# Sharing the upper-half weight conversion between ScalarE and GpSimd in the start-up phase

A Trainium2 kernel in raw Bass, reviewed for correctness before it was run.

## The reference

~~~python
import jax, jax.numpy as jnp
from jax import lax
import numpy as np
D_MODEL = 1024
BATCH = 1
SEQ = 2048
DEPTH = 1
DEC_BATCH = 8
DEC_SEQ = 4
PAST_LEN = 16384
PAGE_SIZE = 128
D_MIX = D_MODEL
GROUP_W = D_MIX // 4
N_HEADS = 4
HEAD_K = GROUP_W // N_HEADS
HEAD_V = GROUP_W // N_HEADS
GLA_RANK = 16
GATE_NORM = 16.0
CONV_W = 3
POOL_WINDOWS = (2, 4, 8, 16)
POOL_GROUP = GROUP_W // len(POOL_WINDOWS)
POOL_BUF = max(POOL_WINDOWS) - 1
N_META = 16
CHUNK = 16
EPS = 1e-6
COLS = (('a_q', GROUP_W), ('a_k', GROUP_W), ('a_v', GROUP_W), ('a_lr', GLA_RANK), ('a_z', GROUP_W),
        ('b_b', GROUP_W), ('b_c', GROUP_W), ('b_v', GROUP_W), ('b_z', GROUP_W),
        ('c_q', GROUP_W), ('c_f', GROUP_W), ('c_i', GROUP_W), ('c_z', GROUP_W),
        ('d_v', GROUP_W), ('d_z', GROUP_W))
D_IN = sum(w for _, w in COLS)
kernel_name = 'hymba_gla_conv_hgrn2_pool_step'
F32 = jnp.float32
def _split_cols(p):
    out = {}
    off = 0
    for name, w in COLS:
        out[name] = p[..., off:off + w]
        off += w
    return out
def _rmsnorm(x, g):
    xf = x.astype(F32)
    y = xf * lax.rsqrt(jnp.mean(xf * xf, axis=-1, keepdims=True) + EPS)
    return (y * g.astype(F32)).astype(x.dtype)
def _head_rmsnorm(o, g):
    bsz, T, H, Dh = o.shape
    of = o.astype(F32)
    y = of * lax.rsqrt(jnp.mean(of * of, axis=-1, keepdims=True) + EPS)
    return (y.reshape(bsz, T, H * Dh) * g.astype(F32)).astype(o.dtype)
def _lower_bounds(gamma):
    p = jax.nn.softmax(gamma.astype(F32), axis=0)
    c = jnp.cumsum(p, axis=0)
    return c - c[0:1]
def _chunked_gated_linear(q, k, v, log_a, s0):
    bsz, T, H, DK = q.shape
    DV = v.shape[-1]
    C = min(CHUNK, T)
    n = -(-T // C)
    pad = n * C - T
    def blocks(a):
        a = jnp.pad(a.astype(F32), ((0, 0), (0, pad), (0, 0), (0, 0)))
        return a.reshape(bsz, n, C, H, a.shape[-1]).transpose(1, 0, 3, 2, 4)
    causal = jnp.tril(jnp.ones((C, C), dtype=bool))[None, None, :, :, None]
    def step(S, blk):
        qc, kc, vc, gc = blk
        b = jnp.cumsum(gc, axis=2)
        decay = jnp.exp(jnp.where(causal, b[:, :, :, None, :] - b[:, :, None, :, :], -jnp.inf))
        scores = jnp.einsum('bhtd,bhsd,bhtsd->bhts', qc, kc, decay)
        o = (jnp.einsum('bhts,bhsv->bhtv', scores, vc)
             + jnp.einsum('bhtd,bhdv->bhtv', qc * jnp.exp(b), S))
        b_last = b[:, :, -1, :]
        S = (jnp.exp(b_last)[..., None] * S
             + jnp.einsum('bhsd,bhsv->bhdv', kc * jnp.exp(b_last[:, :, None, :] - b), vc))
        return S, o
    S, o = lax.scan(step, s0.astype(F32), (blocks(q), blocks(k), blocks(v), blocks(log_a)))
    o = o.transpose(1, 0, 3, 2, 4).reshape(bsz, n * C, H, DV)[:, :T]
    return o.astype(v.dtype), S.astype(s0.dtype)
def _layer(x, l, s_gla, s_conv, s_hgrn, s_pool, pos0, lb,
           norm_pre, norm_post, w_in, gla_w_a2, gla_b_a, gla_norm, conv_w,
           hgrn_norm, pool_w, pool_scale, w_out):
    bsz, T, _ = x.shape
    dt = x.dtype
    h = _rmsnorm(x, norm_pre[l])
    c = _split_cols(h @ w_in[l])
    def heads(a):
        return a.reshape(bsz, T, N_HEADS, -1)
    q_a = c['a_q'] * HEAD_K ** -0.5
    log_a = jax.nn.log_sigmoid((c['a_lr'] @ gla_w_a2[l] + gla_b_a[l]).astype(F32)) / GATE_NORM
    o_a, s_gla_new = _chunked_gated_linear(heads(q_a), heads(c['a_k']), heads(c['a_v']), heads(log_a), s_gla)
    o_a = (_head_rmsnorm(o_a, gla_norm[l]) * jax.nn.silu(c['a_z'])).astype(dt)
    u_b = c['b_c'] * c['b_v']
    ext_b = jnp.concatenate([s_conv.astype(u_b.dtype), u_b], axis=1)
    conv = sum(ext_b[:, j:j + T] * conv_w[l, j] for j in range(CONV_W))
    o_b = (c['b_b'] * conv * jax.nn.silu(c['b_z'])).astype(dt)
    s_conv_new = ext_b[:, T:]
    fx = c['c_f'].astype(F32)
    lb_l = lb[l]
    log_f = jnp.logaddexp(jnp.log(lb_l), jnp.log1p(-lb_l) + jax.nn.log_sigmoid(fx))
    k_c = (1.0 - lb_l) * jax.nn.sigmoid(-fx)
    q_c = jax.nn.silu(c['c_q']) * HEAD_K ** -0.5
    o_c, s_hgrn_new = _chunked_gated_linear(heads(q_c), heads(k_c), heads(c['c_i']), heads(log_f), s_hgrn)
    o_c = (_head_rmsnorm(o_c, hgrn_norm[l]) * jax.nn.silu(c['c_z'])).astype(dt)
    u_d = c['d_v']
    ext_d = jnp.concatenate([s_pool.astype(u_d.dtype), u_d], axis=1)
    cs = jnp.pad(jnp.cumsum(ext_d.astype(F32), axis=1), ((0, 0), (1, 0), (0, 0)))
    pos = pos0 + jnp.arange(T)
    hi = POOL_BUF + 1
    groups = []
    for g, w in enumerate(POOL_WINDOWS):
        sl = slice(g * POOL_GROUP, (g + 1) * POOL_GROUP)
        win = cs[:, hi:hi + T, sl] - cs[:, hi - w:hi - w + T, sl]
        cnt = jnp.minimum(pos + 1, w).astype(F32)[None, :, None]
        groups.append(win / cnt - u_d[..., sl].astype(F32))
    pooled = jnp.stack(groups, axis=2)
    o_d = jnp.einsum('btgc,gcd->btgd', pooled, pool_w[l].astype(F32)).reshape(bsz, T, GROUP_W)
    o_d = (o_d * pool_scale[l] * jax.nn.silu(c['d_z'])).astype(dt)
    s_pool_new = ext_d[:, T:]
    mix = jnp.concatenate([o_a, o_b, o_c, o_d], axis=-1)
    x = x + _rmsnorm(mix @ w_out[l], norm_post[l])
    return x, s_gla_new, s_conv_new, s_hgrn_new, s_pool_new
def setup_inputs(seed: int = 0) -> dict:
    key = jax.random.key(seed)
    ks = jax.random.split(key, 19)
    def nrm(k, shape, scale):
        return jax.random.normal(k, shape, jnp.float32) * scale
    return {
        'x_prompt': nrm(ks[0], (BATCH, SEQ, D_MODEL), 1.0),
        'x_sample': nrm(ks[1], (DEC_BATCH, DEC_SEQ, D_MODEL), 1.0),
        'state_gla': nrm(ks[2], (DEPTH, DEC_BATCH, N_HEADS, HEAD_K, HEAD_V), 0.5),
        'state_conv': nrm(ks[3], (DEPTH, DEC_BATCH, CONV_W - 1, GROUP_W), 1.0),
        'state_hgrn': nrm(ks[4], (DEPTH, DEC_BATCH, N_HEADS, HEAD_K, HEAD_V), 0.5),
        'state_pool': nrm(ks[5], (DEPTH, DEC_BATCH, POOL_BUF, GROUP_W), 1.0),
        'meta_tokens': nrm(ks[6], (N_META, D_MODEL), 1.0),
        'norm_pre': 1.0 + nrm(ks[7], (DEPTH, D_MODEL), 0.1),
        'norm_post': 1.0 + nrm(ks[8], (DEPTH, D_MODEL), 0.1),
        'w_in': nrm(ks[9], (DEPTH, D_MODEL, D_IN), D_MODEL ** -0.5),
        'gla_w_a2': nrm(ks[10], (DEPTH, GLA_RANK, GROUP_W), GLA_RANK ** -0.5),
        'gla_b_a': nrm(ks[11], (DEPTH, GROUP_W), 0.1),
        'gla_norm': 1.0 + nrm(ks[12], (DEPTH, GROUP_W), 0.1),
        'conv_w': nrm(ks[13], (DEPTH, CONV_W, GROUP_W), CONV_W ** -0.5),
        'hgrn_gamma': nrm(ks[14], (DEPTH, GROUP_W), 1.0),
        'hgrn_norm': 1.0 + nrm(ks[15], (DEPTH, GROUP_W), 0.1),
        'pool_w': nrm(ks[16], (DEPTH, len(POOL_WINDOWS), POOL_GROUP, POOL_GROUP), POOL_GROUP ** -0.5),
        'pool_scale': 1.0 + nrm(ks[17], (DEPTH, GROUP_W), 0.1),
        'w_out': nrm(ks[18], (DEPTH, D_MIX, D_MODEL), D_MIX ** -0.5),
    }
def reference(x_prompt, x_sample, state_gla, state_conv, state_hgrn, state_pool,
              meta_tokens, norm_pre, norm_post, w_in, gla_w_a2, gla_b_a, gla_norm,
              conv_w, hgrn_gamma, hgrn_norm, pool_w, pool_scale, w_out):
    lb = _lower_bounds(hgrn_gamma)
    weights = (norm_pre, norm_post, w_in, gla_w_a2, gla_b_a, gla_norm, conv_w,
               hgrn_norm, pool_w, pool_scale, w_out)
    bp = x_prompt.shape[0]
    dt = x_prompt.dtype
    meta = jnp.broadcast_to(meta_tokens.astype(dt)[None], (bp, N_META, D_MODEL))
    hp = jnp.concatenate([meta, x_prompt], axis=1)
    hs = x_sample
    z_rec = jnp.zeros((bp, N_HEADS, HEAD_K, HEAD_V), dt)
    z_conv = jnp.zeros((bp, CONV_W - 1, GROUP_W), dt)
    z_pool = jnp.zeros((bp, POOL_BUF, GROUP_W), dt)
    pg, pc, ph, pp = [], [], [], []
    sg, sc, sh, sp = [], [], [], []
    for l in range(DEPTH):
        hp, a, b, c, d = _layer(hp, l, z_rec, z_conv, z_rec, z_pool, 0, lb, *weights)
        pg.append(a); pc.append(b); ph.append(c); pp.append(d)
        hs, a, b, c, d = _layer(hs, l, state_gla[l], state_conv[l], state_hgrn[l], state_pool[l],
                                PAST_LEN, lb, *weights)
        sg.append(a); sc.append(b); sh.append(c); sp.append(d)
    y_prompt = hp[:, N_META:]
    return (y_prompt, hs, jnp.stack(pg), jnp.stack(pc), jnp.stack(ph), jnp.stack(pp),
            jnp.stack(sg), jnp.stack(sc), jnp.stack(sh), jnp.stack(sp))
_drawn_inputs = setup_inputs
def setup_inputs(seed=0):
    import zlib
    import numpy as np
    out = dict(_drawn_inputs(seed))
    spreads = {}
    factors = {}
    for name, (base, spread) in spreads.items():
        noise = np.random.default_rng([zlib.crc32(name.encode()), seed]).standard_normal(out[name].shape)
        drawn = base * np.exp(spread * noise) if base else spread * noise
        out[name] = __import__('jax').numpy.asarray(drawn.astype(out[name].dtype))
    for name, factor in factors.items():
        out[name] = (out[name] * factor).astype(out[name].dtype)
    return out
~~~

## The kernel before

This version passed the check below.

Parts that the change does not touch are left out, as marked.

~~~python
from contextlib import ExitStack
import concourse.bass as bass
from concourse import mybir
F32 = mybir.dt.float32
F16 = mybir.dt.float16
BF16 = mybir.dt.bfloat16
U8 = mybir.dt.uint8
ACT = mybir.ActivationFunctionType
ALU = mybir.AluOpType
D = 1024
KD = D // 128
GW = 256
NCF, NCU = 319, 1080
HK = 64
RANK = 16
LRG = 3
LRP = 2 * RANK * LRG
LRPAD = 16 * (LRP // 16 + 1)
SEQ = 2048
META = 16
DB, DS = 8, 4
T0 = META + DB * DS
TT = 256
CH = 128
NT = SEQ // TT
POOLB = 15
EPS = 1e-6
SH = 16.0
SW = 256.0
CS = 1.0 / (SH * SW)
OS = 1.0 / SW
LEVELS = (64, 32, 16, 8, 4)
FOURS = (None, 16, 4)
BY_FOUR = 2
LAST = len(LEVELS)
SCALE = (1.0 / 16.0, 1.0)
COL = dict(a_q=0, a_k=256, a_v=512, a_lr=768, a_z=784, b_b=1040, b_c=1296, b_v=1552, b_z=1808,
           c_q=2064, c_f=2320, c_i=2576, c_z=2832, d_v=3088, d_z=3344)
ORDER = ("a_q", "a_k", "c_q", "c_f", "a_v", "c_i", "d_v", "d_z", "a_z", "c_z", "b_b", "b_c", "b_v", "b_z")
AT = {g: n * GW for n, g in enumerate(ORDER)}
NU = 2 * len(ORDER)
NSTAGE = 8
GATES = (("D", "A", "C", "B"), ("D", "A", "B", "C"))
def place(i, g):
    return GATES[min(i, 1)].index(g)
READER = dict(tin=("tcp", 1), lr=("lr", 1), la=("lls", 1), c_f=("zf", 1), c_q=("cqe", 1), a_q=("q", 1), a_k=("k", 1),
# ... lines 47 to 71 left out
SECTION = dict(A=0, B=2, C=4, D=6)
FILLS = fill_order()
FILL = {f: n for n, f in enumerate(FILLS)}
# ... lines 75 to 77 left out
SIGNALS = dict(
# ... lines 79 to 93 left out
FIRST = dict(yst=16, ssx=1, rln=1, rs=1, xn=1, xt=2, hhi=2, hlo=2, vi=1, gs=4, ge=4, gm=6, sc=4, am=4,
# ... lines 95 to 97 left out
TURNED = 3
FEWER = dict(sc=12, am=12)
def nth(name, i, k):
    if name in ("tcp", "tlc"):
        return 1 if i == 0 else 2
    if name in ("xhi", "xlo", "hx", "hl"):
        return (i - TURNED) * SIGNALS[name] + k
    if i == 0:
        return k
    if name == "xin" and i > 1:
        return (i - 1) * SIGNALS[name] - 16 + k
    if name in FEWER and i >= BY_FOUR:
        return FIRST[name] + (BY_FOUR - 1) * SIGNALS[name] + (i - BY_FOUR) * FEWER[name] + k
    return (0 if name in OWN0 else FIRST.get(name, SIGNALS[name])) + (i - 1) * SIGNALS[name] + k
def converted(u):
    return 2 * u + 2 if u < 4 else u + 5
def needed(col):
    return 8 + 8 * ((col + 2 * GW) // (4 * GW))
def dims(i):
    return (T0, 1, T0) if i == 0 else (TT, 2, CH)
def levels(i):
    return (0, 5, 2)[min(i, BY_FOUR)]
def at_score(i, br, lv):
    n = levels(i)
    return br * (n + 1) + min(lv - 1 if i >= BY_FOUR else lv, n)
def subs_done(i, br, lv):
    if i == 0:
        return 2 * br + 2
    return 12 * br + ((2, 6, 10)[lv] if i >= BY_FOUR and lv < LAST else 2 * lv + 2)
# ... lines 127 to 138 left out
def program(nc, a, outs):
    ctx = ExitStack()
    with ctx:
        def sb(name, shape, dt=F32):
            return ctx.enter_context(nc.sbuf_tensor(name, shape, dt))
        def ps(name, cols=512):
            return ctx.enter_context(nc.psum_tensor(name, [128, cols], F32))
# ... lines 146 to 150 left out
        H = [sb(f"h{n}", [128, 2 * KD * TT], F16) for n in range(2)]
# ... lines 152 to 154 left out
        XIN = sb("xin", [128, D])
        XRES = sb("xres", [128, D])
        gpost = sb("gpost", [128, D])
        g_all = sb("G", [128, 6 * TT])
        G = [g_all[:, 512 * n:512 * n + 512].rearrange("p (j t) -> p j t", j=2) for n in range(3)]
        A = sb("A", [128, 8, CH])
        VI = sb("VI", [128, 2, 2 * GW])
        S = [[sb(f"S{br}{n}", [128, 2, HK]) for n in range(2)] for br in range(2)]
        Q = [sb(f"Q{br}", [128, 2, TT]) for br in range(2)]
        K = [sb(f"K{br}", [128, 2, TT]) for br in range(2)]
        B = [sb(f"B{br}", [128, 2, TT]) for br in range(2)]
# ... lines 166 to 179 left out
        V_G, V_PS, V_CW = 0, 2, 3
# ... lines 181 to 188 left out
        SC = [sc[:, 0:512], sc[:, 512:1024]]
# ... lines 190 to 195 left out
        SS = [t[:, :].bitcast(F32).rearrange("p (b j v) -> p b j v", b=DB, j=2) for t in (m_hi, m_lo)]
        KTS = [H_hi[0][:, 512 * (br + 1):512 * (br + 2)].bitcast(F32).rearrange("p (j n) -> p j n", j=2)
# ... lines 198 to 208 left out
        TB = gpost[:, 992:1024].rearrange("p (j b w) -> p j b w", j=2, b=DB)
# ... lines 210 to 212 left out
        TD = spare[:, 288:528].rearrange("p (j b w) -> p j b w", j=2, b=DB)
# ... lines 214 to 273 left out
                return x_late
            return XIN if i else XRES
        def keys_of(i, br, rows):
            if i == 0:
                return KTS[br][0:rows, :, :]
            t = (X2, G[1])[br]
            return t[0:rows, :, :].rearrange("p c (j n) -> p (c j) n", j=2)
        s = {n: ctx.enter_context(nc.semaphore("s_" + n)) for n in SIGNALS}
        s0 = {n: ctx.enter_context(nc.semaphore("f_" + n)) for n in OWN0}
        s["pj"] = ctx.enter_context(nc.semaphore("s_pj"))
        once = {n: ctx.enter_context(nc.semaphore("o_" + n)) for n in (
            "cf32", "cu8", "a2", "lrw", "tin", "pw", "smp", "zero", "cst", "gs", "wlr", "wlrh", "gp",
            "whi", "wlo", "wohi", "wolo", "ylast", "xlate", "lsq", "xlast", "sdec", "vx", "su", "sv", "svout", "tl", "sout", "fin", "pd0",
            "act", "dve", "pool")}
        for n in range(NSTAGE):
            once["wld%d" % n] = ctx.enter_context(nc.semaphore("o_wld%d" % n))
        for n in range(4):
            once["wold%d" % n] = ctx.enter_context(nc.semaphore("o_wold%d" % n))
        given, last = {}, {}
        def sem(name, i):
            return (s0 if i == 0 and name in OWN0 else s)[name]
        def at(name, i, k):
            if i == 1 and k == 0 and name in OWN0:
                i, k = 0, FIRST.get(name, SIGNALS[name])
            return sem(name, i), nth(name, i, k)
# ... lines 299 to 316 left out
        def half(t, hh):
            return t[64 * hh:64 * hh + 64]
        def quad(u):
            return (u - 4) % KD, 2 * GW + 4 * GW * ((u - 4) // KD)
        def crossed(i):
# ... lines 322 to 347 left out
        def _(sp):
            def load_x(i, c):
# ... lines 350 to 355 left out
                elif c == 1 and i == 1:
                    sp.dma_start(x_late, a["x_prompt"][CH:TT, :]).then_inc(once["xlate"], 16)
                    return
                elif c == 1:
                    sp.wait_ge(*(at("xt", i, 2) if i < TURNED else at("xlo", i, 1)))
                if c == 0 and i == 2:
                    sp.wait_ge(once["su"], 4)
                sp.dma_start(XIN[:, :], a["x_prompt"][(i - 1) * TT + c * CH:(i - 1) * TT + c * CH + CH, :]
                             ).then_inc(sem("xin", i), 16)
            def load_res(i, c):
                if i == 0:
                    sp.wait_ge(once["wolo"], 2 * KD)
                    sp.dma_start(XRES[0:META, :], a["meta_tokens"]).then_inc(sem("xre", i), 16)
                    sp.dma_start(XRES[META:T0, :], a["x_sample"].rearrange("b t d -> (b t) d")).then_inc(sem("xre", i), 16)
# ... lines 370 to 380 left out
            def turn_lower(i, c):
                sp.wait_ge(*at("xlo", i, c + 1))
                sp.dma_start_transpose(h_of(i)[1][:, :, c * CH:c * CH + CH], x_halves[1]).then_inc(sem("hl", i), 16)
            def store_y(i, c):
                sp.wait_ge(*at("yo", i, c + 1))
                if i == 0:
                    sp.dma_start(outs["y_sample"].rearrange("b t d -> (b t) d"), XRES[META:T0, :]).then_inc(sem("yst", i), 16)
                    return
                sp.dma_start(outs["y_prompt"][(i - 1) * TT + c * CH:(i - 1) * TT + c * CH + CH, :], XRES[:, :]
                             ).then_inc(sem("yst", i), 16)
            def unit(u):
                if u >= NSTAGE:
                    sp.wait_ge(once["whi"], converted(u - NSTAGE))
                    sp.wait_ge(once["wlo"], converted(u - NSTAGE))
                sp.dma_start(stage[u % NSTAGE], a["w_units"][u].rearrange("p (k n) -> p k n", k=2)
                             ).then_inc(once["wld%d" % (u % NSTAGE)], 16)
            load_x(0, 0)
            sp.dma_start(cf32[:, :], a["c_f32"]).then_inc(once["cf32"], 16)
            sp.dma_start(lr_stage, a["w_lr"].rearrange("p (k n) -> p k n", k=KD)).then_inc(once["lrw"], 16)
            load_x(1, 0)
            load_x(1, 1)
            for u in range(0, 2):
                unit(u)
            sp.dma_start(a2[:, :], a["a2"]).then_inc(once["a2"], 16)
            sp.dma_start(cu8w[:, :], a["c_u8"]).then_inc(once["cu8"], 16)
# ... lines 406 to 417 left out
            for u in range(2 * NSTAGE, NU):
                unit(u)
            sp.dma_start(outs["pool_sample"][:, 0:POOLB - DS, :], a["state_pool"][:, DS:POOLB, :]).then_inc(once["sout"], 16)
            sp.wait_ge(*at("tlc", 0, 1))
            sp.dma_start(outs["conv_sample"].rearrange("b t c -> (b t) c"), tails_at(0)[0:DB * 2, 0:GW]).then_inc(once["sout"], 16)
            sp.dma_start(outs["pool_sample"][:, POOLB - DS:POOLB, :], tails_at(0)[0:DB * DS, GW:2 * GW]).then_inc(once["sout"], 16)
            load_x(2, 0)
            sp.wait_ge(once["sv"], 4)
            for br, name in enumerate(("gla_sample", "hgrn_sample")):
                sp.dma_start(outs[name].rearrange("p (b j v) -> p b j v", b=DB, j=2), SS[br]).then_inc(once["svout"], 16)
            for u in range(2 * KD):
                n, k, col = u % 4, u // 2, 512 * (u % 2)
                if u == 0:
                    sp.wait_ge(once["sout"], 16 * 3)
                    sp.wait_ge(*at("mlo", 0, 4))
                if u >= 4:
                    sp.wait_ge(once["wohi"], u - 3)
                    sp.wait_ge(once["wolo"], u - 3)
                sp.dma_start(wo_stage[n], a["w_out"][128 * k:128 * k + 128, col:col + 512]).then_inc(once["wold%d" % n], 16)
            load_res(0, 0)
# ... lines 438 to 456 left out
            sp.wait_ge(*at("xlo", NT, 2))
            sp.dma_start(XIN[:, :], a["x_prompt"][SEQ - CH:SEQ, :]).then_inc(once["xlast"], 16)
            sp.wait_ge(*at("tlc", NT, 1))
            sp.dma_start(outs["conv_prompt"], tails_at(NT)[0:2, 0:GW]).then_inc(once["fin"], 16)
            sp.dma_start(outs["pool_prompt"], tails_at(NT)[0:POOLB, GW:2 * GW]).then_inc(once["fin"], 16)
            sp.wait_ge(*at("st", NT, 4))
            for br, name in enumerate(("gla_prompt", "hgrn_prompt")):
                for hh in range(2):
                    for j in range(2):
                        sp.dma_start(outs[name][2 * j + hh, :, :], half(S[br][0], hh)[:, j, :]).then_inc(once["fin"], 16)
            for c in range(2):
                for n in range(2):
                    sp.wait_ge(once["ylast"], 2 * c + n + 1)
                    sp.dma_start(outs["y_prompt"][(NT - 1) * TT + c * CH:(NT - 1) * TT + c * CH + CH, 512 * n:512 * n + 512],
                                 (XRES, XIN)[c][:, 512 * n:512 * n + 512]).then_inc(sem("yst", NT), 16)
            sp.wait_ge(*at("yst", 0, 16))
            sp.wait_ge(*at("yst", NT, 64))
            sp.wait_ge(once["sout"], 16 * 3)
            sp.wait_ge(once["svout"], 16 * 2)
            sp.wait_ge(once["fin"], 16 * 10)
        def level_parts(i, br, lv):
            h = LEVELS[lv]
            pre = (slice(None),) * 2
            L, R = pre + (slice(0, h),), pre + (slice(h, 2 * h),)
            Gv, Bv, Qv, Kv = (split(x, lv) for x in (g_of(i, br, lv), b_of(i, br), q_of(i, br), k_of(i, br)))
            return Gv, Bv, Qv, Kv, L, R, pre + (slice(h - 1, h),)
        def four_exponents(i, br, lv):
# ... lines 484 to 495 left out
            for a_ in range(3):
                pool.tensor_tensor(later(queries, w, a_), from_[:, :, a_ + 1:4],
                                   ends[:, :, a_:a_ + 1].broadcast_to([128, 128 // w, 3 - a_, w]), ALU.subtract
                                   ).then_inc(*give(pool, "gs", i, n + a_ + 1))
            pool.tensor_tensor(blocks(keys, w)[:, :, 0:3], ends[:, :, 0:3].broadcast_to([128, 128 // w, 3, w]),
                               from_[:, :, 0:3], ALU.subtract).then_inc(*give(pool, "gs", i, n + 4))
        def four_factors(i, br, lv):
            (keys, queries), w, n = g_four(i, br, lv), FOURS[lv], mults_done(i, br, lv) - 4
# ... lines 504 to 511 left out
        def last_exponents(i, br):
# ... lines 513 to 522 left out
            pool.tensor_tensor(later_pairs(i, queries), in_blocks(i, fours)[:, :, :, 2:4],
                               in_blocks(i, fours)[:, :, :, 1:2].broadcast_to(list(later_pairs(i, queries).shape)),
                               ALU.subtract).then_inc(*give(pool, "gs", i, n + 1))
            twos = b[:, :, 0:T].rearrange("p j (b w) -> p j b w", w=2)
            pool.tensor_tensor(keys[:, :, 0:T].rearrange("p j (b w) -> p j b w", w=2),
                               twos[:, :, :, 1:2].broadcast_to([128, 2, T // 2, 2]), twos, ALU.subtract
                               ).then_inc(*give(pool, "gs", i, n + 2))
        def last_factors(i, br):
            (keys, queries), n = g_last(i, br), mults_done(i, br, LAST) - 3
# ... lines 532 to 545 left out
        def exponents(i, br, lv):
# ... lines 547 to 561 left out
            pool.wait_ge(*own(pool))
            pool.tensor_tensor(Gv[R], Bv[R], mid, ALU.subtract).then_inc(*give(pool, "gs", i, subs_done(i, br, lv) - 1))
            pool.tensor_tensor(Gv[L], mid, Bv[L], ALU.subtract).then_inc(*give(pool, "gs", i, subs_done(i, br, lv)))
        def factors(i, br, lv):
            if lv == LAST:
# ... lines 567 to 596 left out
                return
            bc = b[:, :, :].rearrange("p j (c t) -> p j c t", c=2)
            pool.tensor_tensor(g[:, :, 0:TT].rearrange("p j (c t) -> p j c t", c=2),
                               bc[:, :, :, CH - 1:CH].broadcast_to([128, 2, 2, CH]), bc, ALU.subtract
                               ).then_inc(*give(pool, "ks", i, br + 1))
        def key_product(i, br):
            T, NC, C = dims(i)
            pool.wait_ge(*at("ke", i, br + 1))
            pool.wait_ge(*at("sc", i, 2 * at_score(i, br, LAST) + 2))
            pool.wait_ge(*own(pool))
            k = k_of(i, br)[:, :, 0:T]
            pool.tensor_tensor(k, k, ke_of(i, br)[:, :, 0:T], ALU.mult).then_inc(*give(pool, "kh", i, br + 1))
        @block.gpsimd
        def _(_pool):
            for hh in range(2):
                pool.memset(A[:, 4 * hh:4 * hh + 4, :], 0.0).then_inc(*give1(pool, "zero"))
            pool.memset(spare[0:T0, 0:192], 0.0).then_inc(*give1(pool, "zero"))
            pool.wait_ge(*own(pool))
            pool.memset(lrb[LRP:LRP + 1, :], 1.0).then_inc(*give1(pool, "zero"))
            exponents(0, 0, LAST)
            key_exponents(0, 0)
            factors(0, 0, LAST)
            key_exponents(0, 1)
            key_exponents(1, 0)
            exponents(0, 1, LAST)
            key_product(0, 0)
            exponents(1, 0, 0)
            factors(0, 1, LAST)
            exponents(1, 0, 1)
            key_product(0, 1)
            factors(1, 0, 0)
            factors(1, 0, 1)
            exponents(1, 0, 2)
            exponents(1, 0, 3)
            factors(1, 0, 2)
            factors(1, 0, 3)
            exponents(1, 0, 4)
            factors(1, 0, 4)
            exponents(1, 0, LAST)
            factors(1, 0, LAST)
            exponents(1, 1, 0)
            exponents(1, 1, 1)
# ... lines 639 to 694 left out
            if n >= 2:
                before = FILLS[n - 2]
                who, k = reader(*before)
                pe.wait_ge(*at(who, before[0], k))
        def proj(i, name, js=(0, 1)):
            T, NC, C = dims(i)
            (hi, lo), b, col = h_of(i), bank(i, name), AT[name]
            if 0 in js:
                fill_wait(i, name)
            if i <= 1 and 0 in js:
                pe.wait_ge(*at("hhi", i, 2 * NC))
                pe.wait_ge(*at("hlo", i, 2 * NC))
                pe.wait_ge(once["whi"], needed(col))
                pe.wait_ge(once["wlo"], needed(col))
            for j in js:
                for n, (w, h) in enumerate(((w_hi, hi), (w_hi, lo), (w_lo, hi))):
                    for k in range(KD):
                        m = pe.matmul(b[:, j * T:(j + 1) * T], w[:, k, col + 128 * j:col + 128 * j + 128], h[:, k, :],
                                      start=(n == 0 and k == 0), stop=(n == 2 and k == KD - 1))
            if 1 in js:
                m.then_inc(s["pj"], 1)
        def values_proj(i, c, parts=(0, 1)):
            T, NC, C = dims(i)
            (hi, lo), b, col = h_of(i), bank(i, "vi%d" % c), AT["a_v"]
            if 0 in parts:
                fill_wait(i, "vi%d" % c)
            if i <= 1 and 0 in parts:
                pe.wait_ge(*at("hhi", i, 2 * NC))
                pe.wait_ge(*at("hlo", i, 2 * NC))
                pe.wait_ge(once["whi"], needed(col))
                pe.wait_ge(once["wlo"], needed(col))
            todo = [(h, w, k) for h, w in ((hi, w_hi), (hi, w_lo), (lo, w_hi)) for k in range(KD)]
            for n, (h, w, k) in enumerate(todo):
                if n // 12 in parts:
                    m = pe.matmul(b[0:C, :], h[:, k, c * CH:c * CH + C], w[:, k, col:col + 2 * GW],
                                  start=(n == 0), stop=(n == 23))
            if 1 in parts:
                m.then_inc(s["pj"], 1)
        def low_rank(i):
            T, NC, C = dims(i)
            (hi, lo), b = h_of(i), bank(i, "lr")
            fill_wait(i, "lr")
# ... lines 737 to 750 left out
        def log_alpha(i):
            T, NC, C = dims(i)
# ... lines 753 to 761 left out
        def transpose_x(i, c):
            if i >= TURNED:
                return
            T, NC, C = dims(i)
# ... lines 766 to 777 left out
        def scores(i, br, lv):
            T, NC, C = dims(i)
# ... lines 780 to 801 left out
            for c in range(NC):
                for j in range(2):
                    for hh in range(2):
# ... lines 805 to 808 left out
                        else:
                            for u in range(2):
                                L = half(g, hh)[:, j, c * CH + 64 * u:c * CH + 64 * u + 64]
                                R = L.rearrange("p (b w) -> p b w", w=2 * h)[:, :, h:2 * h]
# ... lines 813 to 857 left out
        def transpose_keys(i, br):
            T, NC, C = dims(i)
# ... lines 860 to 869 left out
        def updates(i, br):
            T, NC, C = dims(i)
            n = META if i == 0 else CH
            KT = keys_of(i, br, n)
# ... lines 874 to 882 left out
        def attend(i, br):
            T, NC, C = dims(i)
# ... lines 885 to 895 left out
        def recall(i, br, parts=(0, 1, 2, 3)):
            T, NC, C = dims(i)
# ... lines 898 to 920 left out
        def pool_product(i):
            T, NC, C = dims(i)
# ... lines 923 to 944 left out
        def head_sums(i, br):
            T, NC, C = dims(i)
# ... lines 947 to 950 left out
            X = x_of(i, "AC"[br])
# ... lines 952 to 962 left out
        def out_product(i, c, n):
            T, NC, C = dims(i)
            hi, lo = m_of(i)
            if n == 0:
                pe.wait_ge(*at("mlo", i, 4))
                if i == 0:
                    pe.wait_ge(once["wohi"], 2 * KD)
                    pe.wait_ge(once["wolo"], 2 * KD)
                    pe.wait_ge(once["sv"], 4)
                elif c == 1:
                    pe.wait_ge(*at("yo", i, 1))
# ... lines 974 to 1010 left out
        def tails_out(i):
            b = bank(i, "tails")
            fill_wait(i, "tails")
            if i == 0:
                pe.wait_ge(once["tl"], 2)
                todo = ((tl, 0, DB * 2, 0), (tl, DB * 2, DB * DS, GW))
            else:
# ... lines 1018 to 1023 left out
        def sample_updates(n):
            br, j = n // 2, n % 2
            pe.wait_ge(once["vx"], n + 1)
            if n == 0:
                pe.wait_ge(*at("hlo", 1, 4))
# ... lines 1029 to 1262 left out
        def evac(i, name, out, sem, k, scale=CS):
            T, NC, C = dims(i)
# ... lines 1265 to 1277 left out
        def upper(u):
            k = 2 * u
            act.wait_ge(once["wld%d" % (u % NSTAGE)], 16 * (u // NSTAGE + 1))
            if u >= 4:
                k, col = quad(u)
                act.activation(w_hi[:, k, col:col + 4 * GW], stage[u % NSTAGE].rearrange("p k n -> p (k n)"), ACT.Copy,
                               scale=gs[:, k:k + 1]).then_inc(*give1(act, "whi"))
                return
            for n in range(2):
                act.activation(w_hi[:, k + n, 0:2 * GW], stage[u % NSTAGE][:, n, :], ACT.Copy,
                               scale=gs[:, k + n:k + n + 1]).then_inc(*give1(act, "whi"))
        def w_out_upper(u):
            n, k, col = u % 4, u // 2, 512 * (u % 2)
            act.wait_ge(once["wold%d" % n], 16 * (u // 4 + 1))
            act.activation(wo_hi[:, k, col:col + 512], wo_stage[n], ACT.Copy, scale=SW).then_inc(*give1(act, "wohi"))
        def x_norm(i, c):
            T, NC, C = dims(i)
            if i == 1 and c == 1:
                act.wait_ge(once["xlate"], 16)
            else:
                act.wait_ge(*at("xin", i, 16 * (c + 1) if i else 32))
# ... lines 1299 to 1318 left out
        def x_hi(i, c):
# ... lines 1320 to 1322 left out
            T, NC, C = dims(i)
            if i >= 2 and c == 0:
                act.wait_ge(*filled(i - 2, "c_z"))
                if i == 2:
                    act.wait_ge(*at("yp", 0, 2))
                    act.wait_ge(once["su"], 4)
            for n in range(2):
                act.wait_ge(*at("xt", i, 2 * c + n + 1))
# ... lines 1331 to 1333 left out
        def low_rank_out(i):
            T, NC, C = dims(i)
# ... lines 1336 to 1341 left out
        def alpha_log(i):
            T, NC, C = dims(i)
            E = k_of(i, 0)[:, :, 0:T]
# ... lines 1345 to 1352 left out
        def forget_log(i):
            T, NC, C = dims(i)
            E = q_of(i, 1)[:, :, 0:T]
# ... lines 1356 to 1359 left out
        def forget_key(i):
            T, NC, C = dims(i)
# ... lines 1362 to 1364 left out
        def query_log(i):
            T, NC, C = dims(i)
            E = e_of(i)[:, :, 0:T]
# ... lines 1368 to 1371 left out
        def query_sigmoid(i):
            T, NC, C = dims(i)
            E = e_of(i)[:, :, 0:T]
# ... lines 1375 to 1383 left out
        def values_out(i, c):
            T, NC, C = dims(i)
# ... lines 1386 to 1389 left out
        def level_exp(i, br, lv):
            if lv == LAST:
                T, (keys, queries) = dims(i)[0], g_last(i, br)
                for n, v in ((1, later_pairs(i, queries)), (0, keys[:, :, 0:T])):
                    act.wait_ge(*at("gs", i, subs_done(i, br, lv) - n))
                    act.activation(v, v, ACT.Exp, scale=SCALE[br]).then_inc(*give(act, "ge", i, exps_done(i, br, lv) - n))
                return
            if i >= BY_FOUR and lv > 0:
                keys, queries = g_four(i, br, lv)
                for n, v in ((1, queries), (0, blocks(keys, FOURS[lv])[:, :, 0:3])):
                    act.wait_ge(*at("gs", i, subs_done(i, br, lv) - n))
                    act.activation(v, v, ACT.Exp, scale=SCALE[br]).then_inc(*give(act, "ge", i, exps_done(i, br, lv) - n))
                return
            g = g_of(i, br, lv)[:, :, :]
            act.wait_ge(*at("gs", i, subs_done(i, br, lv)))
            act.activation(g, g, ACT.Exp, scale=SCALE[br]).then_inc(*give(act, "ge", i, exps_done(i, br, lv)))
        def decays(i, br):
            T, NC, C = dims(i)
# ... lines 1408 to 1415 left out
            if i == 1:
                act.wait_ge(once["sdec"], 2 * (br + 1))
            if i:
                act.wait_ge(*at("st", i - 1, dims(i - 1)[1] * (br + 1)))
            act.activation(dec[br][:, :, 0:9 if i == 0 else 2], ends, ACT.Exp, scale=SCALE[br]).then_inc(*give(act, "dc", i, br + 1))
        def key_decays(i, br):
            T, NC, C = dims(i)
# ... lines 1423 to 1425 left out
        def keys_out(i, br):
            T, NC, C = dims(i)
# ... lines 1428 to 1433 left out
        def pooling_values(i):
            T, NC, C = dims(i)
            X1 = z_of(i)
            P = pair(bank(i, "d_v"), T)
            act.wait_ge(*filled(i, "d_v"))
            if i:
# ... lines 1440 to 1444 left out
                return
            act.wait_ge(once["wlo"], converted(23))
            act.activation(X1[:, :, POOLB:POOLB + META], P[:, :, 0:META], ACT.Copy, scale=CS).then_inc(*give1(act, "act"))
            for j in range(2):
# ... lines 1449 to 1451 left out
        def square(i, br):
            T, NC, C = dims(i)
# ... lines 1454 to 1460 left out
        def inv_rms(i, br):
            T, NC, C = dims(i)
            act.wait_ge(*at("ns", i, br + 1))
            X = x_of(i, "AC"[br])[:, :, 0:T]
# ... lines 1465 to 1474 left out
        def gate_in(i, g):
# ... lines 1476 to 1478 left out
            elif g == "B":
                act.wait_ge(*at("cv", i, 6))
                act.wait_ge(*at("hz", i, 4))
                if i == 0:
                    act.wait_ge(once["tl"], 2)
            else:
                act.wait_ge(*at("mg", i, n))
            evac(i, g.lower() + "_z", z_of(i), "zev", n + 1)
        def gate_log(i, g):
            T, NC, C = dims(i)
# ... lines 1489 to 1493 left out
        def gate_sigmoid(i, g):
            T, NC, C = dims(i)
# ... lines 1496 to 1498 left out
        def mix_hi(i, g):
            T, NC, C = dims(i)
            n, k = place(i, g), SECTION[g]
            act.wait_ge(*at("mg", i, n + 1))
            if n == 0 and i == 1:
                act.wait_ge(once["svout"], 16 * 2)
            elif n == 0 and i:
                act.wait_ge(*at("yp", i - 1, 4))
# ... lines 1507 to 1510 left out
        def y_norm(i, c):
            T, NC, C = dims(i)
# ... lines 1513 to 1527 left out
        def last_norm(c):
            for n in range(2):
# ... lines 1530 to 1533 left out
                act.activation(junk[:, 0:512], (SC[n][:, :] if c else op[:, 512 * n:512 * n + 512]), ACT.Square, scale=OS,
                               accum_out=sy[:, 2 + 2 * c + n:3 + 2 * c + n]).then_inc(*give1(act, "lsq"))
            act.wait_ge(*own(act))
            act.activation(sy[:, c:c + 1], sy[:, 2 + 2 * c:3 + 2 * c], ACT.Identity,
# ... lines 1538 to 1560 left out
        def _(_act):
# ... lines 1562 to 1570 left out
            x_hi(1, 0)
            low_rank_out(0)
            upper(2)
            upper(3)
            x_norm(1, 1)
            upper(4)
            alpha_log(0)
            x_hi(1, 1)
            a_key(0)
            a_query(0)
            upper(5)
            low_rank_out(1)
            upper(6)
            upper(7)
            alpha_log(1)
            level_exp(0, 0, LAST)
            upper(8)
            upper(9)
            upper(10)
            upper(11)
            upper(12)
            a_query(1)
            upper(13)
            key_decays(0, 0)
            upper(14)
            a_key(1)
            upper(15)
            forget_log(0)
            tails_copy()
            upper(16)
            upper(17)
            upper(18)
            upper(19)
            values_out(0, 0)
            upper(20)
            upper(21)
            decays(0, 0)
            query_log(0)
            forget_key(0)
            key_decays(0, 1)
            upper(22)
            upper(23)
            upper(24)
            forget_log(1)
            query_sigmoid(0)
            upper(25)
            keys_out(0, 0)
            key_decays(1, 0)
# ... lines 1619 to 1815 left out
            square(NT, 1)
            gate_sigmoid(NT, "B")
            gate_in(NT, "C")
            mix_hi(NT, "B")
            gate_log(NT, "C")
            inv_rms(NT, 1)
            gate_sigmoid(NT, "C")
            mix_hi(NT, "C")
            last_norm(0)
            last_norm(1)
        def lower(u):
            k = 2 * u
            dve.wait_ge(once["whi"], converted(u))
            if u >= 4:
                k, col = quad(u)
                dve.scalar_tensor_tensor(w_lo[:, k, col:col + 4 * GW], stage[u % NSTAGE].rearrange("p k n -> p (k n)"),
                                         gs[:, k:k + 1], w_hi[:, k, col:col + 4 * GW], ALU.mult, ALU.subtract
                                         ).then_inc(*give1(dve, "wlo"))
                return
            for n in range(2):
                col = slice(0, 2 * GW)
                dve.scalar_tensor_tensor(w_lo[:, k + n, col], stage[u % NSTAGE][:, n, :], gs[:, k + n:k + n + 1],
                                         w_hi[:, k + n, col], ALU.mult, ALU.subtract).then_inc(*give1(dve, "wlo"))
        def w_out_lower(u):
            n, k, col = u % 4, u // 2, 512 * (u % 2)
            dve.wait_ge(once["wohi"], u + 1)
            dve.scalar_tensor_tensor(wo_lo[:, k, col:col + 512], wo_stage[n], SW, wo_hi[:, k, col:col + 512], ALU.mult,
                                     ALU.subtract).then_inc(*give1(dve, "wolo"))
        def x_scale(i, c):
            if i >= TURNED:
                return
            T, NC, C = dims(i)
            dve.wait_ge(*at("rs", i, c + 1))
            X = xin_of(i, c)[0:C, :]
# ... lines 1850 to 1856 left out
        def x_lo(i, c):
# ... lines 1858 to 1860 left out
            T, NC, C = dims(i)
# ... lines 1862 to 1867 left out
        def alpha_sum(i):
            T, NC, C = dims(i)
            E = k_of(i, 0)[:, :, 0:T]
# ... lines 1871 to 1873 left out
        def running_sum(i, br, t):
            T, NC, C = dims(i)
# ... lines 1876 to 1885 left out
        def forget_in(i):
            T, NC, C = dims(i)
            z, E = k_of(i, 1)[:, :, 0:T], q_of(i, 1)[:, :, 0:T]
            dve.wait_ge(*filled(i, "c_f"))
            if i > 1:
                dve.wait_ge(*at("kt", i - 1, 2))
            dve.tensor_scalar(z, pair(bank(i, "c_f"), T), CS, None, ALU.mult).then_inc(*give(dve, "zf", i, 1))
            if i > 1:
                dve.wait_ge(*at("o", i - 1, 4))
            dve.wait_ge(*own(dve))
            dve.scalar_tensor_tensor(E, z, -1.0, z, ALU.mult, ALU.max).then_inc(*give(dve, "fab", i, 1))
        def forget_sum(i):
            T, NC, C = dims(i)
# ... lines 1899 to 1904 left out
        def query_in(i):
            T, NC, C = dims(i)
# ... lines 1907 to 1910 left out
            dve.wait_ge(*own(dve))
            dve.tensor_scalar(z, pair(bank(i, "c_q"), T), CS, None, ALU.mult).then_inc(*give(dve, "cqe", i, 1))
            dve.wait_ge(*own(dve))
            dve.scalar_tensor_tensor(E, z, -1.0, z, ALU.mult, ALU.max).then_inc(*give(dve, "qab", i, 1))
        def query_min(i):
            T, NC, C = dims(i)
# ... lines 1917 to 1919 left out
        def query_silu(i):
            T, NC, C = dims(i)
# ... lines 1922 to 1984 left out
        def query_decay(i, br):
            T, NC, C = dims(i)
# ... lines 1987 to 1991 left out
        def states(i, br, c):
            T, NC, C = dims(i)
# ... lines 1994 to 2007 left out
        def sample_decay(br):
            dve.wait_ge(*at("o", 0, br + 1))
            dve.wait_ge(*at("dc", 0, br + 1))
            for j in range(2):
                Sv = SS[br][:, :, j, :]
                dve.tensor_tensor(Sv, Sv, dec[br][:, j, 1:9].unsqueeze(2).broadcast_to([128, DB, HK]),
                                  ALU.mult).then_inc(*give1(dve, "sdec"))
        def sample_add(n):
            br, j = n // 2, n % 2
            Sv = SS[br][:, :, j, :]
            dve.wait_ge(once["su"], n + 1)
            dve.wait_ge(*own(dve))
            dve.tensor_tensor(Sv, Sv, op[:, 512 * (n % 2):512 * (n % 2) + 512].rearrange("p (b v) -> p b v", b=DB),
                              ALU.add).then_inc(*give1(dve, "sv"))
        def pooling(i):
            T, NC, C = dims(i)
            X1 = z_of(i)
            X3, X4 = win_of(i)
            L = LD0 if i == 0 else T + POOLB
# ... lines 2027 to 2048 left out
            for n, (hh, j, src, w) in enumerate(((0, 0, X3, 2), (1, 0, X4, 4), (0, 1, X3, 8), (1, 1, X4, 16))):
                out, win, u = half(X3, hh)[:, j, 15:L], half(src, hh)[:, j, 15:L], half(X1, hh)[:, j, 15:L]
                if i == 0:
                    m = META + 1
                    dve.tensor_tensor(out[:, 0:m], win[:, 0:m], half(rcnt, hh)[:, j, :], ALU.mult).then_inc(*give1(dve, "pd0"))
                    dve.wait_ge(*own(dve))
                    dve.tensor_tensor(out[:, 0:m], out[:, 0:m], u[:, 0:m], ALU.subtract).then_inc(*give1(dve, "dve"))
# ... lines 2056 to 2059 left out
            if i == 0:
                for j in range(2):
                    m = dve.tensor_copy(tl[:, j, 16:48].rearrange("p (b w) -> p b w", w=DS),
                                        seqs(X1, 32, DB, POOLB + DS, POOLB, POOLB + DS)[:, j])
                m.then_inc(*give1(dve, "tl"))
            else:
                dve.wait_ge(*own(dve))
            dve.tensor_copy(tailD[:, :, :], X1[:, :, META:META + POOLB] if i == 0 else X1[:, :, T:T + POOLB]
                            ).then_inc(*give(dve, "hz", i, 2))
        def pool_out(i):
            T, NC, C = dims(i)
# ... lines 2071 to 2083 left out
        def convolution(i):
            T, NC, C = dims(i)
            X1 = z_of(i)
            X4 = win_of(i)[1]
            L = LB0 if i == 0 else T + 2
            P = pair(bank(i, "b_v"), T)
# ... lines 2090 to 2117 left out
            if i == 0:
                dve.tensor_copy(tl[:, :, 0:16].rearrange("p j (b w) -> p j b w", w=2), seqs(X1, 18, DB, 2 + DS, 4, 6)
                                ).then_inc(*give1(dve, "tl"))
            dve.tensor_copy(tailB[:, :, :], X1[:, :, META:META + 2] if i == 0 else X1[:, :, T:T + 2]).then_inc(*give(dve, "hz", i, 4))
        def conv_out(i):
            T, NC, C = dims(i)
            X4 = win_of(i)[1]
            P = pair(bank(i, "b_b"), T)
# ... lines 2126 to 2137 left out
        def normalise(i, br):
            T, NC, C = dims(i)
            dve.wait_ge(*at("nr", i, br + 1))
            for j in range(2):
                X = x_of(i, "AC"[br])[:, j, 0:T]
                m = dve.scalar_tensor_tensor(X, M0[:, j * TT:j * TT + T], vec[:, V_G + br, j:j + 1], X, ALU.mult, ALU.mult)
            m.then_inc(*give(dve, "on", i, br + 1))
        def gate_abs(i, g):
            T, NC, C = dims(i)
# ... lines 2147 to 2157 left out
        def gate_min(i, g):
            T, NC, C = dims(i)
# ... lines 2160 to 2163 left out
        def gate(i, g):
            T, NC, C = dims(i)
# ... lines 2166 to 2172 left out
        def mix_lo(i, g):
            T, NC, C = dims(i)
# ... lines 2175 to 2179 left out
        def y_out(i, c):
            T, NC, C = dims(i)
# ... lines 2182 to 2196 left out
        def last_out(c):
            R = XIN if c else XRES
# ... lines 2199 to 2460 left out
_INS = ("x_prompt", "x_sample", "state_conv", "state_pool", "meta_tokens", "norm_post", "w_out")
_OUTS = (("y_prompt", (SEQ, D), (1, SEQ, D)), ("y_sample", (DB, DS, D), (DB, DS, D)),
# ... lines 2463 to 2503 left out
def kernel(**inputs):
# ... lines 2505 to 2509 left out
    def add(name, x):
        arrays["in_" + name] = x
        aps[name] = nc.dram_tensor("in_" + name, x.shape, mybir.dt.from_np(x.dtype), kind="ExternalInput").ap()
# ... lines 2513 to 2544 left out
    outs = {name: nc.dram_tensor("out_" + name, shape, F32, kind="ExternalOutput").ap() for name, shape, _ in _OUTS}
# ... lines 2546 to 2551 left out
~~~

## The change

During start-up the input weights arrive as 28 staged units. Each is scaled and split into a high fp16 part and a low fp16 remainder. The change takes six of the high-part conversions (units 6, 9, 12, 15, 18 and 21) off ScalarE and places them in GpSimd's program, counted on a new semaphore `whp`. VectorE's remainder step waits on whichever engine produced the high part. The stage loads and the projections now wait on `wlo` alone, since a finished remainder implies a finished high part.

~~~diff
--- before.py
+++ after.py
@@ -108,10 +108,15 @@
         return (i - 1) * SIGNALS[name] - 16 + k
     if name in FEWER and i >= BY_FOUR:
         return FIRST[name] + (BY_FOUR - 1) * SIGNALS[name] + (i - BY_FOUR) * FEWER[name] + k
     return (0 if name in OWN0 else FIRST.get(name, SIGNALS[name])) + (i - 1) * SIGNALS[name] + k
+HELPED = (6, 9, 12, 15, 18, 21)
 def converted(u):
     return 2 * u + 2 if u < 4 else u + 5
+def uppers(u):
+    return converted(u) - sum(1 for h in HELPED if h <= u)
+def helped(u):
+    return HELPED.index(u) + 1
 def needed(col):
     return 8 + 8 * ((col + 2 * GW) // (4 * GW))
 def dims(i):
     return (T0, 1, T0) if i == 0 else (TT, 2, CH)
@@ -282,9 +287,9 @@
         s0 = {n: ctx.enter_context(nc.semaphore("f_" + n)) for n in OWN0}
         s["pj"] = ctx.enter_context(nc.semaphore("s_pj"))
         once = {n: ctx.enter_context(nc.semaphore("o_" + n)) for n in (
             "cf32", "cu8", "a2", "lrw", "tin", "pw", "smp", "zero", "cst", "gs", "wlr", "wlrh", "gp",
-            "whi", "wlo", "wohi", "wolo", "ylast", "xlate", "lsq", "xlast", "sdec", "vx", "su", "sv", "svout", "tl", "sout", "fin", "pd0",
+            "whi", "whp", "wlo", "wohi", "wolo", "ylast", "xlate", "lsq", "xlast", "sdec", "vx", "su", "sv", "svout", "tl", "sout", "fin", "pd0",
             "act", "dve", "pool")}
         for n in range(NSTAGE):
             once["wld%d" % n] = ctx.enter_context(nc.semaphore("o_wld%d" % n))
         for n in range(4):
@@ -389,9 +394,8 @@
                 sp.dma_start(outs["y_prompt"][(i - 1) * TT + c * CH:(i - 1) * TT + c * CH + CH, :], XRES[:, :]
                              ).then_inc(sem("yst", i), 16)
             def unit(u):
                 if u >= NSTAGE:
-                    sp.wait_ge(once["whi"], converted(u - NSTAGE))
                     sp.wait_ge(once["wlo"], converted(u - NSTAGE))
                 sp.dma_start(stage[u % NSTAGE], a["w_units"][u].rearrange("p (k n) -> p k n", k=2)
                              ).then_inc(once["wld%d" % (u % NSTAGE)], 16)
             load_x(0, 0)
@@ -605,25 +609,37 @@
             pool.wait_ge(*at("sc", i, 2 * at_score(i, br, LAST) + 2))
             pool.wait_ge(*own(pool))
             k = k_of(i, br)[:, :, 0:T]
             pool.tensor_tensor(k, k, ke_of(i, br)[:, :, 0:T], ALU.mult).then_inc(*give(pool, "kh", i, br + 1))
+        def upper_helped(u):
+            k, col = quad(u)
+            pool.wait_ge(once["gs"], 1)
+            pool.wait_ge(once["wld%d" % (u % NSTAGE)], 16 * (u // NSTAGE + 1))
+            pool.tensor_scalar(w_hi[:, k, col:col + 4 * GW], stage[u % NSTAGE].rearrange("p k n -> p (k n)"),
+                               gs[:, k:k + 1], None, ALU.mult).then_inc(*give1(pool, "whp"))
         @block.gpsimd
         def _(_pool):
             for hh in range(2):
                 pool.memset(A[:, 4 * hh:4 * hh + 4, :], 0.0).then_inc(*give1(pool, "zero"))
             pool.memset(spare[0:T0, 0:192], 0.0).then_inc(*give1(pool, "zero"))
             pool.wait_ge(*own(pool))
             pool.memset(lrb[LRP:LRP + 1, :], 1.0).then_inc(*give1(pool, "zero"))
+            upper_helped(6)
+            upper_helped(9)
             exponents(0, 0, LAST)
             key_exponents(0, 0)
             factors(0, 0, LAST)
             key_exponents(0, 1)
             key_exponents(1, 0)
+            upper_helped(12)
+            upper_helped(15)
             exponents(0, 1, LAST)
             key_product(0, 0)
+            upper_helped(18)
             exponents(1, 0, 0)
             factors(0, 1, LAST)
             exponents(1, 0, 1)
+            upper_helped(21)
             key_product(0, 1)
             factors(1, 0, 0)
             factors(1, 0, 1)
             exponents(1, 0, 2)
@@ -703,9 +719,8 @@
                 fill_wait(i, name)
             if i <= 1 and 0 in js:
                 pe.wait_ge(*at("hhi", i, 2 * NC))
                 pe.wait_ge(*at("hlo", i, 2 * NC))
-                pe.wait_ge(once["whi"], needed(col))
                 pe.wait_ge(once["wlo"], needed(col))
             for j in js:
                 for n, (w, h) in enumerate(((w_hi, hi), (w_hi, lo), (w_lo, hi))):
                     for k in range(KD):
@@ -720,9 +735,8 @@
                 fill_wait(i, "vi%d" % c)
             if i <= 1 and 0 in parts:
                 pe.wait_ge(*at("hhi", i, 2 * NC))
                 pe.wait_ge(*at("hlo", i, 2 * NC))
-                pe.wait_ge(once["whi"], needed(col))
                 pe.wait_ge(once["wlo"], needed(col))
             todo = [(h, w, k) for h, w in ((hi, w_hi), (hi, w_lo), (lo, w_hi)) for k in range(KD)]
             for n, (h, w, k) in enumerate(todo):
                 if n // 12 in parts:
@@ -1579,32 +1593,26 @@
             a_key(0)
             a_query(0)
             upper(5)
             low_rank_out(1)
-            upper(6)
             upper(7)
             alpha_log(1)
             level_exp(0, 0, LAST)
             upper(8)
-            upper(9)
             upper(10)
             upper(11)
-            upper(12)
             a_query(1)
             upper(13)
             key_decays(0, 0)
             upper(14)
             a_key(1)
-            upper(15)
             forget_log(0)
             tails_copy()
             upper(16)
             upper(17)
-            upper(18)
             upper(19)
             values_out(0, 0)
             upper(20)
-            upper(21)
             decays(0, 0)
             query_log(0)
             forget_key(0)
             key_decays(0, 1)
@@ -1824,9 +1832,12 @@
             last_norm(0)
             last_norm(1)
         def lower(u):
             k = 2 * u
-            dve.wait_ge(once["whi"], converted(u))
+            if u in HELPED:
+                dve.wait_ge(once["whp"], helped(u))
+            else:
+                dve.wait_ge(once["whi"], uppers(u))
             if u >= 4:
                 k, col = quad(u)
                 dve.scalar_tensor_tensor(w_lo[:, k, col:col + 4 * GW], stage[u % NSTAGE].rearrange("p k n -> p (k n)"),
                                          gs[:, k:k + 1], w_hi[:, k, col:col + 4 * GW], ALU.mult, ALU.subtract
~~~

## The check

The check is the build for the chip, then a run in the instruction-level simulator with its race detector on. The run must end, and the outputs must be finite and agree with the reference within bounds. The ways it can end:

A. it passes
B. a data race: two accesses to the same memory (SBUF, PSUM or DRAM) that nothing orders, a PSUM bank conflict among them
C. a semaphore race: a wait that different increments can meet, or an increment or clear that is not ordered with a wait and can change what the wait sees
D. deadlock or hang: instructions wait on each other for ever, whether the build finds the cycle, the simulator stops, or the run times out
E. NaN or inf turns up in an output or on the way
F. wrong values: finite, but they differ from the reference by more than the check allows
G. a read of memory that was never written or still holds another tile's data, or an access out of bounds
H. the build refuses the kernel: no space, an operand or instruction that the hardware rules do not allow, or a check of the builder such as low-precision accumulation
I. the chip stops the program with an error

## The review, before the run

**Counts.** `converted(27)` is 32. ScalarE now gives `whi` 26 increments and GpSimd gives `whp` six.
- `uppers(5)=10`, `uppers(7)=12-1=11` and `uppers(8)=13-1=12`, which match ScalarE's new order.
- `helped` gives 1 to 6 in GpSimd's order.
- `wlo` still reaches 32, and `needed` tops out at 32. Safe.
- An omitted wait on `whi` above 26 would never be met; none is visible.

**Stage reuse.** `unit(u)` now waits only for `wlo >= converted(u-8)`. `lower(u-8)` itself waited for `whi` or `whp`, so the chain Pool/ACT → DVE → SP orders the old read before the new DMA. `pooling_values` reuses memory behind `wlo >= converted(23)`, which covers the helped units the same way. Safe.

**wld waits.** GpSimd waits for 16 (u=6), 32 (9, 12, 15) and 48 (18, 21). The next load of the same slot needs `lower(u)`, which needs this very conversion. No later increment can meet an earlier wait.

**w_hi to TensorE.** Dropping the `whi` wait is sound: `wlo >= 16` means `lower(4..11)` finished, each after its producer.

**Operand forms and numerics.** `tensor_scalar` with a `[128,1]` fp32 scalar, fp32 SBUF in and the same `w_hi` slice out needs no PSUM. The low part is computed from whatever `w_hi` holds, so rounding differences are absorbed. `gs` is guarded by `once["gs"]`; that a count of 1 is enough rests on omitted code. `own(pool)` may now name a `whp` count, which is still the latest Pool instruction.

**Order across engines: the least trusted place.** Previously no weight conversion waited directly in GpSimd's queue. Now `lower(12)` blocks VectorE until Pool reaches `upper_helped(12)`. Pool must first pass `key_exponents(0, 1)` and `key_exponents(1, 0)`.

- `upper_helped(6)` and `upper_helped(9)` come before any Pool wait on VectorE's sums. `unit(9)` needs only `wlo >= 4`. Safe.
- `exponents(0,0,LAST)` needs the branch-0 running sum. `level_exp(0,0,LAST)` precedes `upper(8)` on ScalarE, so that sum already had to precede `lower(8)`. Safe.
- `key_exponents(0,1)` reads the branch-1 sum for trip 0. That comes from `c_f`: `forget_in(0)` on VectorE, `forget_log(0)` on ScalarE, then `forget_sum(0)` and `running_sum` on VectorE.

The `c_f` projection starts at column 768, and `needed(768)=16`, so it requires `lower(11)`. In the old ScalarE order `forget_log(0)` follows `upper(12)` to `upper(15)`. While TensorE projects `c_f` and ScalarE runs those conversions, the natural VectorE work is `lower(12)` and its successors. VectorE's body is unchanged and not shown.

If `lower(12)` stands before `forget_sum(0)`, a cycle closes. VectorE waits for `whp >= 3`. Pool stands at `key_exponents(0,1)` waiting for the running sum. That sum is queued behind `lower(12)`. ScalarE then stops at `upper(20)` at the latest, because `unit(20)` needs `wlo >= 17`, which is `lower(12)`.

Only an order with the whole branch-1 sum ahead of `lower(12)` avoids this. The eight-slot ring permits that, but VectorE would trail ScalarE by about four units.

The later helpers carry similar risk. `upper_helped(18)` sits behind `key_product(0,0)`, which needs the scores. `upper_helped(21)` sits behind `factors(0,1,LAST)`, which should need the branch-1 query that follows `query_sigmoid(0)`. That step comes after `upper(24)` on ScalarE, so `lower(21)` probably precedes it on VectorE.

Races look closed by transitive waits, and values are unchanged if the program runs. The doubt is progress.

Chances: A 0.28, B 0.03, C 0.02, D 0.62, E 0.01, F 0.01, G 0.01, H 0.02, I 0.00.

Forecast: D

## The result

The version failed with a data race.

~~~text
RaceCondition: Serialization hazard (Pool instruction with Q7 core 0 writing SBUF partitions 96-111 then Pool instruction with Q7 core 6 writing SBUF partitions 96-111): the earlier instruction is Pool instruction #8 and engine Pool is only synchronized with Pool instructions through #7 when the current instruction issues; two Q7 cores both reading, or both writing, the same 16 SBUF partitions at the same time can corrupt data and hang the Pool engine (seen on trn2 hardware). Make the Pool engine wait for the earlier instruction's completion before it issues the current one.
Earlier instruction:
I-361 :  PL Memset wait:S[o_zero]>=3 out=[dt.float32@lrb_set+24576:[[256, 1], [1, 256]]] mode=Const constant=1065353216  update:S[o_zero]++1
Current instruction:
I-364 :  PL TensorScalarPtr wait:S[o_wld6]>=16 out=[dt.float16@w_hi_set+7680:[[28672, 128], [1, 1024]]] in=[dt.float32@wo_lo_set+2048:[[4096, 128], [1, 1024]], dt.float32@cf32_set+258:[[319, 128], [1, 1]]] op0=AluOpType.mult reverse0=False op1=AluOpType.bypass reverse1=False apply_transpose=False is_tensor_scalar_addr=False is_scalar_tensor_tensor=False is_tensor_tensor_scan=False negate_second_output=False  update:S[o_whp]++1
~~~

## The repair

A later version passed the same check. Against the failing version:

~~~diff
--- before.py
+++ after.py
@@ -606,45 +606,46 @@
         def key_product(i, br):
             T, NC, C = dims(i)
             pool.wait_ge(*at("ke", i, br + 1))
             pool.wait_ge(*at("sc", i, 2 * at_score(i, br, LAST) + 2))
             pool.wait_ge(*own(pool))
             k = k_of(i, br)[:, :, 0:T]
             pool.tensor_tensor(k, k, ke_of(i, br)[:, :, 0:T], ALU.mult).then_inc(*give(pool, "kh", i, br + 1))
         def upper_helped(u):
             k, col = quad(u)
+            pool.wait_ge(*own(pool))
             pool.wait_ge(once["gs"], 1)
             pool.wait_ge(once["wld%d" % (u % NSTAGE)], 16 * (u // NSTAGE + 1))
             pool.tensor_scalar(w_hi[:, k, col:col + 4 * GW], stage[u % NSTAGE].rearrange("p k n -> p (k n)"),
                                gs[:, k:k + 1], None, ALU.mult).then_inc(*give1(pool, "whp"))
         @block.gpsimd
         def _(_pool):
             for hh in range(2):
                 pool.memset(A[:, 4 * hh:4 * hh + 4, :], 0.0).then_inc(*give1(pool, "zero"))
             pool.memset(spare[0:T0, 0:192], 0.0).then_inc(*give1(pool, "zero"))
             pool.wait_ge(*own(pool))
             pool.memset(lrb[LRP:LRP + 1, :], 1.0).then_inc(*give1(pool, "zero"))
             upper_helped(6)
             upper_helped(9)
             exponents(0, 0, LAST)
             key_exponents(0, 0)
             factors(0, 0, LAST)
-            key_exponents(0, 1)
-            key_exponents(1, 0)
             upper_helped(12)
             upper_helped(15)
+            key_exponents(0, 1)
+            upper_helped(18)
+            key_exponents(1, 0)
             exponents(0, 1, LAST)
+            upper_helped(21)
             key_product(0, 0)
-            upper_helped(18)
             exponents(1, 0, 0)
             factors(0, 1, LAST)
             exponents(1, 0, 1)
-            upper_helped(21)
             key_product(0, 1)
             factors(1, 0, 0)
             factors(1, 0, 1)
             exponents(1, 0, 2)
             exponents(1, 0, 3)
             factors(1, 0, 2)
             factors(1, 0, 3)
             exponents(1, 0, 4)
             factors(1, 0, 4)
~~~

## Which parts matter

Each of these was run through the same check:

- only the part of the repair at lines 615 to 615 (from `pool.wait_ge(once["gs"], 1)`) of the failing version: deadlocked ("DeadlockException: Deadlock detected! / simulate(): machine quiescent with 23 timeline(s) still parked — deadlock: /   core 0 I-10507: parked on SemWait { wait: SyncWait { sync_type: semaphore, id: 120, ant_name: Some("s_fab"), wait_mode: sem_ge_imm, wait_value: Some(1), wait_reg: None }, receive_overhead_ns: 8 }")
- only the part of the repair at lines 631 to 637 (from `key_exponents(0, 1)`) of the failing version: failed with a data race, as before
- only the part of the repair at lines 641 to 641 (from `upper_helped(21)`) of the failing version: failed with a data race, as before
- the repair without its part at lines 615 to 615 (from `pool.wait_ge(once["gs"], 1)`) of the failing version: failed with a data race, as before
- the repair without its part at lines 631 to 637 (from `key_exponents(0, 1)`) of the failing version: deadlocked ("DeadlockException: Deadlock detected! / simulate(): machine quiescent with 23 timeline(s) still parked — deadlock: /   core 0 I-10503: parked on SemWait { wait: SyncWait { sync_type: semaphore, id: 120, ant_name: Some("s_fab"), wait_mode: sem_ge_imm, wait_value: Some(1), wait_reg: None }, receive_overhead_ns: 8 }")
- the repair without its part at lines 641 to 641 (from `upper_helped(21)`) of the failing version: passed the check

## Why

**The fault.** `upper_helped(6)` follows `pool.memset(lrb[LRP:LRP + 1, :], 1.0)` in GpSimd's program with no wait on GpSimd's own completion between them. `LRP` is 2·16·3 = 96, so the memset writes a single row that starts at partition 96. The message attributes that write to Q7 core 0: cores are evidently dealt out from the instruction's start partition. The `tensor_scalar` in `upper_helped` covers 128 partitions from partition 0, so core 6 writes partitions 96–111.

The two cores then write in the same group of 16 partitions with nothing that orders one after the other. The Trainium skill, "GPSIMD Engine Reference", states that consecutive Pool instructions are no barrier between the cores. Its fixed mapping of core k to partitions 16k to 16k+15 would put both writes on core 6, so the split between cores 0 and 6 rests on the message.

The bytes do not overlap. `lrb_set+24576` is 96·256, row 96 of `lrb`. `w_hi_set+7680` is 2·3584 + 512, which is k=2, col=512 from `quad(6)`. The hazard is two cores on one partition group, not a shared address.

The waits in `upper_helped` are `pool.wait_ge(once["gs"], 1)` and the one on `wld6`. The second counts a stage load issued by SP. The message confirms that neither covers the memset: Pool is synchronized "only … through #7" and the memset is #8.

The memset itself is safe against its predecessors. `pool.wait_ge(*own(pool))` stands before it, printed as `S[o_zero]>=3`, after the two `A` memsets and the `spare` memset. Those three start at partition 0 and have no wait among themselves.

**The repair.** `pool.wait_ge(*own(pool))`, inserted at line 615, removes the race. Without it the rest of the repair still races; with it alone the race message is gone. It is a cure, because it makes GpSimd wait for the memset to complete, as the message asks.

**A second fault behind the first.** With line 615 alone the run deadlocks with 23 timelines parked; the one printed waits for `s_fab` ≥ 1. The move at lines 631–637 removes this, and alone it leaves the race as before.

- The waiter wants `fab`, which `forget_in` gives on VectorE.
- In GpSimd's failing order, `key_exponents(0, 1)` and `key_exponents(1, 0)` stand before `upper_helped(12)` and `upper_helped(15)`. `upper_helped(18)` stands after `key_product(0, 0)`, and `upper_helped(21)` later still.
- `lower(u)` on VectorE waits for `whp` at `helped(u)`.
- If a helped `lower` stands ahead of `forget_in` on VectorE, `fab` waits for GpSimd. GpSimd in turn may wait, ahead of that helper, at a `key_exponents` or later step that needs the sums built from `fab`, or work queued behind the parked waiter.

The repair puts 12 and 15 before `key_exponents(0, 1)`, 18 before `key_exponents(1, 0)` and 21 before `key_product(0, 0)`. VectorE's order and the other parked timelines are not printed. The cycle is therefore an inference, and which helper closes it is open. Whether `s_fab` ≥ 1 belongs to trip 0 or trip 1 depends on `OWN0`, which is also not printed.

**No part in it.** The deletion at line 641 removes the old call of `upper_helped(21)`, a duplicate once the move has added the new one. The repair without that deletion passed. It saves a second conversion of the same unit.

**Not settled.** A single wait before `upper_helped(6)`, together with the move, might be enough (not run).

## On a chip

The race could do harm on a chip if the two writes overlap in time, which was not measured: the tool message says such overlap can corrupt data and hang the Pool engine, as seen on trn2 hardware. The skill page "GPSIMD Engine Reference" supports the lack of a barrier between Pool instructions; it does not describe two cores writing one partition group. The deadlock behind it comes from the program's own waits, so it should hang a chip too (not run).

## The review in hindsight

The step that went wrong is "Races look closed by transitive waits". The review traced order between engines (Pool, ACT, DVE, SP) and took order inside GpSimd's queue for granted. It even remarked that `own(pool)` "is still the latest Pool instruction", without noticing that `upper_helped` never waits on it.

The visible code hinted at the gap, though that the two writes fall to different cores came out only in the message. `key_product` and the `exponents` body both carry `pool.wait_ge(*own(pool))`, and so does the line just before the `lrb` memset, whose first row is `LRP` = 96. The three memsets before it start at partition 0 and need no such wait. The new call follows that memset directly with a 128-partition write, and the skill page says consecutive Pool instructions are no barrier.

The forecast of D described a real second fault. With the race cured alone, the run deadlocks on `s_fab`, in line with the kind of cycle the review drew (which of its cycles is not shown), and moving the helpers earlier cured it. It was not the first failure, because GpSimd reaches `upper_helped(6)` before any of its own steps in such a cycle.

## What to carry to other kernels

When work is moved onto GpSimd, check each new instruction against every Pool instruction before or after it that no completion wait orders with it, as well as against other engines. If two of them start at different partitions, different Q7 cores can touch the same 16 partitions even when the bytes differ, so wait on the earlier one's completion. Then place each new producer in GpSimd's order against every wait ahead of it, and ask whether the consumer's queue must move first. A race reported early can hide a deadlock later, so rerun after each cure.
